# A change to a kernel

A Trainium2 kernel in raw Bass for eight cores. Each change is traced through the code before it is run; then its result is given, and at the end why.

## The inputs

From the reference program:

~~~python
D_MODEL = 1024
BATCH = 8
SEQ = 2048
DEPTH = 1
GRID_W = 64
MEM_LEN = 256
NA_HEADS = 8
NA_HEAD_DIM = 64
NA_WIDTH = NA_HEADS * NA_HEAD_DIM
NA_KH_MAX = 8
NA_KW = 16
NA_QB = 16
NA_KB = 32
HG_HEADS = 4
HG_KDIM = 128
HG_VDIM = 128
HG_QK = HG_HEADS * HG_KDIM
HG_V = HG_HEADS * HG_VDIM
HG_CHUNK = 64
MEM_HEADS = 4
MEM_HEAD_DIM = 128
MEM_WIDTH = MEM_HEADS * MEM_HEAD_DIM
N_BRANCH = 3
D_FF = 4 * D_MODEL
ALPHA = (2.0 * DEPTH) ** 0.25
BETA = (8.0 * DEPTH) ** -0.25
LN_EPS = 1e-5
RMS_EPS = 1e-6
_IN_SIZES = (NA_WIDTH, NA_WIDTH, NA_WIDTH, HG_QK, HG_V, HG_V, HG_QK, HG_QK, MEM_WIDTH, N_BRANCH * D_MODEL)
_IN_COL_SCALE = (1.0, 1.0, BETA, 1.0, BETA, 1.0, 1.0, 1.0, 1.0, 1.0)
IN_COLS = sum(_IN_SIZES)
def setup_inputs(seed: int = 0) -> dict:
    key = jax.random.key(seed)
    ks = jax.random.split(key, 20)
    f32 = jnp.float32
    nrm = lambda k, shape, s: jax.random.normal(k, shape, f32) * s
    col_scale = jnp.asarray(np.concatenate([np.full(n, s, np.float32) for n, s in zip(_IN_SIZES, _IN_COL_SCALE)]))
    mem_kv_scale = jnp.concatenate([jnp.ones((MEM_WIDTH,), f32), jnp.full((MEM_WIDTH,), BETA, f32)])
    return {
        "x": nrm(ks[0], (BATCH, SEQ, D_MODEL), 1.0),
        "mem": nrm(ks[1], (BATCH, MEM_LEN, D_MODEL), 1.0),
        "ln_emb_g": 1.0 + nrm(ks[2], (D_MODEL,), 0.02),
        "ln_emb_b": nrm(ks[3], (D_MODEL,), 0.02),
        "w_in": nrm(ks[4], (DEPTH, D_MODEL, IN_COLS), D_MODEL ** -0.5) * col_scale,
        "na_rpb": nrm(ks[5], (DEPTH, NA_HEADS, 2 * NA_KH_MAX - 1, 2 * NA_KW - 1), 0.02),
        "hg_lb_logits": nrm(ks[6], (2, DEPTH + 1, HG_QK), 0.5),
        "hg_norm_g": 1.0 + nrm(ks[7], (DEPTH, HG_V), 0.02),
        "w_mem_kv": nrm(ks[8], (DEPTH, D_MODEL, 2 * MEM_WIDTH), D_MODEL ** -0.5) * mem_kv_scale,
        "w_branch_na": nrm(ks[9], (DEPTH, NA_WIDTH, D_MODEL), BETA * NA_WIDTH ** -0.5),
        "w_branch_hg": nrm(ks[10], (DEPTH, HG_V, D_MODEL), BETA * HG_V ** -0.5),
        "w_branch_mem": nrm(ks[11], (DEPTH, MEM_WIDTH, D_MODEL), BETA * MEM_WIDTH ** -0.5),
        "w_out": nrm(ks[12], (DEPTH, D_MODEL, D_MODEL), BETA * D_MODEL ** -0.5),
        "ln1_g": 1.0 + nrm(ks[13], (DEPTH, D_MODEL), 0.02),
        "ln1_b": nrm(ks[14], (DEPTH, D_MODEL), 0.02),
        "w_ff1": nrm(ks[15], (DEPTH, D_MODEL, D_FF), BETA * D_MODEL ** -0.5),
        "w_ff2": nrm(ks[16], (DEPTH, D_FF, D_MODEL), BETA * D_FF ** -0.5),
        "ln2_g": 1.0 + nrm(ks[17], (DEPTH, D_MODEL), 0.02),
        "ln2_b": nrm(ks[18], (DEPTH, D_MODEL), 0.02),
    }
~~~

## The kernel

This version passes the check below. Parts that the changes do not touch are left out, as marked.

~~~python
import numpy as np
from contextlib import ExitStack
import concourse.bass as bass
import concourse.mybir as mybir
from concourse.bass_utils import run_bass_kernel_spmd
F32 = mybir.dt.float32
BF16 = mybir.dt.bfloat16
AF = mybir.ActivationFunctionType
ALU = mybir.AluOpType
T = 2048
D = 1024
NT = 16
ALPHA = 2.0 ** 0.25
LN_EPS = 1e-5
RMS_EPS = 1e-6
NEG = -30000.0
class Arena:
    def __init__(self, big, cap_bytes):
        self.big = big
        self.cap = cap_bytes
    def at(self, off, shape, dt):
        n = 1
        for s in shape[1:]:
            n *= s
        esz = 4 if dt == F32 else 2
        assert off % 4 == 0
        assert off + n * esz <= self.cap, (off, shape, self.cap)
        ap = self.big[:, off // 2: off // 2 + n * esz // 2]
        if dt == F32:
            ap = ap.bitcast(F32)
        if len(shape) == 3:
            ap = ap.rearrange("p (a b) -> p a b", a=shape[1])
        elif len(shape) == 4:
            ap = ap.rearrange("p (a b c) -> p a b c", a=shape[1], b=shape[2])
        if shape[0] != 128:
            ap = ap[0:shape[0]]
        return ap
class Bump:
    def __init__(self, arena, lo, hi):
        self.a = arena
        self.lo = lo
        self.hi = hi
        self.top = lo
    def alloc(self, shape, dt):
        n = 1
        for s in shape[1:]:
            n *= s
        nbytes = n * (4 if dt == F32 else 2)
        nbytes = (nbytes + 63) // 64 * 64
        off = self.top
        assert off + nbytes <= self.hi, ("arena overflow", off, nbytes, self.hi)
        self.top += nbytes
        return self.a.at(off, shape, dt)
def _na_plan():
    rs = lambda r: int(np.clip(r - 4, 0, 24))
    plan = {}
    for j in range(16):
        lo = rs(2 * j) // 2
        hi = (rs(2 * j + 1) + 7) // 2
        plan[j] = list(range(lo, hi + 1))
    return plan
# ... lines 62 to 66 left out
    c0 = np.clip(qc - 8, 0, 48)
# ... lines 68 to 76 left out
def _na_tables(rpb):
# ... lines 78 to 97 left out
    return bias, mask
def _na_offsets(j):
    plan = _na_plan()
    chunks = plan[j]
    delta0 = chunks[0] - j
    boff = (delta0 + 3) * 128
    if 2 <= j <= 13:
        assert len(chunks) == 5 and delta0 == -2
        moff = 0
    else:
        moff = 640 + {0: 0, 1: 512, 14: 1024, 15: 1536}[j]
    return chunks, boff, moff
def _hg_masks():
    s = np.arange(128)[:, None]
    t = np.arange(128)[None, :]
    same = (s // 64) == (t // 64)
    mf = (same & (s <= t)).astype(np.float32)
    mb = (same & (s >= t)).astype(np.float32)
    return mf, mb
CAP = 211968
KB = 1024
class Eng:
    def __init__(self, e):
        self.e = e
        self.held = None
        self.passed = {}
    def wait_ge(self, sem, value):
        if value <= 0 or self.passed.get(sem.name, 0) >= value:
            return
        if self.held is not None:
            self.e.wait_ge(self.held[0], self.held[1])
        self.held = (sem, value)
        self.passed[sem.name] = value
    def go(self, ins, sem=None):
        if self.held is not None:
            ins._wait_ge(self.held[0], self.held[1])
            self.held = None
        if sem is not None:
            ins.then_inc(sem, 1)
    def dma(self, out, in_, sem):
        if self.held is not None:
            self.e.wait_ge(self.held[0], self.held[1])
            self.held = None
        self.e.dma_start(out=out, in_=in_).then_inc(sem, 16)
def build_program():
    nc = bass.Bass("TRN2", target_bir_lowering=False)
    def din(name, shape):
        return nc.dram_tensor(name, list(shape), F32, kind="ExternalInput").ap()
# ... lines 146 to 165 left out
    y_d = nc.dram_tensor("y", [T, D], F32, kind="ExternalOutput").ap()
    with ExitStack() as stack:
        big = stack.enter_context(nc.sbuf_tensor("big", [128, CAP // 2], BF16))
        pp = [stack.enter_context(nc.psum_tensor(f"pp{i}", [128, 1024], F32)) for i in range(4)]
        A = Arena(big, CAP)
        pe, act, dve, pool, sp = Eng(nc.tensor), Eng(nc.scalar), Eng(nc.vector), Eng(nc.gpsimd), Eng(nc.sync)
        def bank(k):
            return pp[k // 2][:, (k % 2) * 512:(k % 2) * 512 + 512]
        def sem(name):
            return stack.enter_context(nc.semaphore(name))
        def wsrc(ap):
            return ap.rearrange("(c p) n -> p c n", p=128)
        cb = Bump(A, 0, 12 * KB)
        ident = cb.alloc([128, 128], F32)
        hgm = cb.alloc([128, 2, 128], F32)
        lbl = cb.alloc([128, 16], F32)
# ... lines 182 to 184 left out
        hgn = cb.alloc([128, 4], F32)
        identb = cb.alloc([128, 128], BF16)
        epsln = cb.alloc([128, 1], F32)
        epsrms = cb.alloc([128, 1], F32)
        lnsm = [cb.alloc([128, 32], F32) for _ in range(6)]
        rec_s = [cb.alloc([128, 8], F32) for _ in range(4)]
        scanm = cb.alloc([128, 1024], BF16)
# ... lines 192 to 195 left out
        RA, RB, RC, RD, TOP = 20 * KB, 52 * KB, 100 * KB, 132 * KB, CAP
        x0T = A.at(RA, [128, 8, T], BF16)
        NX = 8
        xs = [A.at(RB + 4 * KB * i, [128, D], F32) for i in range(NX)]
        xb = [A.at(RB + 37 * KB + 2 * KB * i, [128, D], BF16) for i in range(4)]
        y_naT = A.at(RB, [128, 4, T], BF16)
        y_hgT = A.at(RB + 16 * KB, [128, 4, T], BF16)
        y_memT = A.at(RB + 32 * KB, [128, 4, T], BF16)
        ph = Bump(A, RC, TOP)
        wbuf = [ph.alloc([128, 8, 640], BF16) for _ in range(2)]
        ph_mark = ph.top
        qT = ph.alloc([128, 4, T], BF16)
        kT = ph.alloc([128, 4, T], BF16)
        vaug = ph.alloc([128, 16, 8, 66], BF16)
        namask = ph.alloc([128, 2688], F32)
        nabias = [ph.alloc([128, 896], F32) for _ in range(2)]
        sc = [ph.alloc([128, 640], F32) for _ in range(3)]
        pT = [ph.alloc([128, 640], BF16) for _ in range(3)]
        yst = ph.alloc([128, 16, 128], F32)
        wna = [A.at(RC, [128, 8, 512], BF16), A.at(RC + 8 * KB, [128, 8, 512], BF16),
               yst.rearrange("p a b -> p (a b)").bitcast(BF16).rearrange("p (a b) -> p a b", a=8)]
        nx = Bump(A, RB + 16 * KB, RB + 48 * KB)
        Bh = [nx.alloc([128, 2688], BF16) for _ in range(4)]
        ystraw = nx.alloc([128, 16, 2, 66], F32)
        recn = lnsm[5][:, 0:32].rearrange("p (j h o) -> p j h o", j=16, h=2)
        HGQ, HGF, HGB, HGO = 0, 1, 2, 3
        hp = Bump(A, RC, TOP)
        whs = [hp.alloc([128, 8, 128], BF16) for _ in range(4)]
        whv = A.at(hp.top, [128, 8, 512], BF16)
        sogT = hp.alloc([128, T], F32)
        vh = hp.alloc([128, 16, 512], BF16)
        vblk = hp.alloc([128, 16, 256], BF16)
        q32 = hp.alloc([128, T], F32)
        sK = hp.alloc([128, T], F32)
        GI = hp.alloc([128, T], F32)
# ... lines 231 to 244 left out
        junk = hz.alloc([128, 4, 128], BF16)
        ph.top = ph_mark
        memst = [ph.alloc([128, D], F32) for _ in range(2)]
        memT = ph.alloc([128, 8, 256], BF16)
        kmT = ph.alloc([128, 4, 256], BF16)
        vma = ph.alloc([128, 2, 4, 130], BF16)
        qmT = ph.alloc([128, 4, T], BF16)
        pm = [ph.alloc([128, 8, 512], BF16) for _ in range(2)]
        ystm = [ph.alloc([128, 512], F32) for _ in range(2)]
        mergedT = A.at(RC, [128, 8, T], BF16)
        wout = A.at(RD, [128, 8, D], BF16)
# ... lines 256 to 273 left out
        NXB = 2
        x1b = [hr.alloc([128, D], BF16), A.at(148 * KB, [128, D], BF16)]
        NG, NL = 8, 3
        d_const, d_gb = sem("d_const"), sem("d_gb")
        g_eps, v_lb, a_lb, v_om = sem("g_eps"), sem("v_lb"), sem("a_lb"), sem("v_om")
        d_x0 = [sem(f"d_x0_{i}") for i in range(NX)]
        d_id, v_g0, v_x0 = sem("d_id"), sem("v_g0"), sem("v_x0")
        v_st0, v_ag0, a_sq0, v_rc0, v_nm0 = (sem(n) for n in ("v_st0", "v_ag0", "a_sq0", "v_rc0", "v_nm0"))
        a_ln0, p_tr0, a_x0T = sem("a_ln0"), sem("p_tr0"), sem("a_x0T")
        d_wna = [sem(f"d_wna{i}") for i in range(3)]
        d_mask, d_nab = sem("d_mask"), [sem("d_nab0"), sem("d_nab1")]
        g_ones, p_naw, a_nae, g_bias = sem("g_ones"), sem("p_naw"), sem("a_nae"), sem("g_bias")
        p_sc, v_sc, a_pT, p_av, a_av = (sem(n) for n in ("p_sc", "v_sc", "a_pT", "p_av", "a_av"))
        v_rcn, v_yst, p_yna, a_yna = (sem(n) for n in ("v_rcn", "v_yst", "p_yna", "a_yna"))
        d_whs, d_whv = [sem(f"d_whs{i}") for i in range(4)], sem("d_whv")
        g_scm, p_hgw, a_hge, g_idb = sem("g_scm"), sem("p_hgw"), sem("a_hge"), sem("g_idb")
        a_G, g_K, v_I, a_X, v_kt, a_E, v_qt, g_eT = (sem(n) for n in (
            "a_G", "g_K", "v_I", "a_X", "v_kt", "a_E", "v_qt", "g_eT"))
        g_vz, d_vb, p_T, a_T, p_kv, v_R, g_S = (sem(n) for n in ("g_vz", "d_vb", "p_T", "a_T", "p_kv", "v_R", "g_S"))
        p_A, v_At, p_o, a_sq, a_rl1, a_rsd, a_on, p_yT, v_y3 = (sem(n) for n in (
            "p_A", "v_At", "p_o", "a_sq", "a_rl1", "a_rsd", "a_on", "p_yT", "v_y3"))
        d_wkv, d_wmq, d_mem = [sem("d_wk"), sem("d_wv")], sem("d_wmq"), [sem("d_mem0"), sem("d_mem1")]
# ... lines 296 to 314 left out
                start_order.append(("t", 4 + r // 2))
        for tb in range(1, 4):
            for r in range(12):
                start_order.append(("p", tb, r))
                if r % 3 == 2 and tb < 3:
                    start_order.append(("t", 4 * tb + 4 + r // 3))
        na_order = [x[1:] for x in start_order if x[0] == "p"]
        def na_group(tb, r):
            return na_order.index((tb, r))
        na_heads = [(hb, h, j) for hb in range(4) for h in (2 * hb, 2 * hb + 1) for j in range(NT)]
        HV0, HV1 = 10, 6
        def hg_index(kind, h, n):
            if kind == "v":
                return 8 + n if n < HV0 else 12 + n
            if kind == HGO:
                return 28 + 16 * h + n + (4 if h < 3 else 0)
            if h == 0:
                return {HGQ: 0, HGF: 4, HGB: 8 + HV0}[kind] + n
            return 28 + 16 * (h - 1) + {HGF: 0, HGQ: 8, HGB: 12}[kind] + n
# ... lines 334 to 336 left out
        def hg_slot(i):
            b = (7 - i) // 2 if i < 8 else (i - 8) // 2
            return b, (i - (6 - 2 * b) if i < 8 else 2 + i - (8 + 2 * b))
        def hg_cols(ap, b):
            return ap.rearrange("p (s n) -> p s n", s=8)[:, 3 - b:5 + b:2 * b + 1, :]
        def half_of(d, j):
            return j if d == 0 else 1 - j
        def H2(ap, hv):
            return ap[:, hv * 1024:(hv + 1) * 1024]
        def Q(ap, qr):
            return ap[:, qr * 512:(qr + 1) * 512]
        def resid_at(n):
            if n in (30, 31):
                return n - 23
            return n // 4 if n % 4 == 2 and n < 28 else None
        tail_order = []
        for i in range(NT + 2):
# ... lines 354 to 381 left out
        def lncol(slot, c, n=1):
            return lnsm[slot][:, c:c + n]
        def sp_program():
# ... lines 385 to 396 left out
            for h in range(8):
                sp.wait_ge(g_bias, 5 * (h - 1))
                sp.dma(nabias[h % 2], nab_d[h], d_nab[h % 2])
            for h in range(4):
# ... lines 401 to 414 left out
            for i in range(NT):
# ... lines 416 to 420 left out
                if i == 9:
                    sp.dma(g1, lnp_d[2:3, :].to_broadcast([128, D]), d_g1)
                    sp.dma(b1, lnp_d[3:4, :].to_broadcast([128, D]), d_g1)
                sp.dma(x1[i], x_d[i * 128:(i + 1) * 128, :], d_x1[i])
            sp.wait_ge(v_r3, 16)
            sp.dma(g2, lnp_d[4:5, :].to_broadcast([128, D]), d_g2)
            sp.dma(b2, lnp_d[5:6, :].to_broadcast([128, D]), d_g2)
            for i in range(NT):
                sp.wait_ge(v_out, i + 1)
                sp.dma(y_d[i * 128:(i + 1) * 128, :], x1[i], d_y)
            sp.e.wait_ge(d_y, 16 * NT)
        def pool_program():
# ... lines 433 to 435 left out
            for blk in (2, 0, 1):
                if blk == 0:
                    pool.wait_ge(d_id, 16)
                    pool.go(e.tensor_copy(out=identb, in_=ident), g_idb)
                pool.dma(wna[blk].rearrange("p c n -> p (c n)"), w_na_d[blk], d_wna[blk])
            pool.go(e.memset(vaug[:, :, :, 64:66], 1.0), g_ones)
            pool.wait_ge(v_x0, 16)
            pool.wait_ge(p_tr0, 16)
            pool.wait_ge(d_mask, 16)
            for h in range(8):
                pool.wait_ge(d_nab[h % 2], 16 * (h // 2 + 1))
                pool.wait_ge(v_sc, 16 * (h - 3))
                if h >= 2:
                    pool.wait_ge(p_sc, 16 * (h - 2) + 2)
                for (m0, m1, b0) in ((0, 640, 128), (640, 1152, 384), (1152, 1664, 256), (1664, 2176, 128),
                                     (2176, 2688, 0)):
                    pool.go(e.tensor_tensor(out=Bh[h % 4][:, m0:m1], in0=namask[:, m0:m1],
                                            in1=nabias[h % 2][:, b0:b0 + (m1 - m0)], op=ALU.add), g_bias)
            pool.wait_ge(p_naw, 48)
            for kind in (HGQ, HGF):
                pool.dma(whs[kind].rearrange("p c n -> p (c n)"), w_hgs_d[0, kind], d_whs[kind])
            pool.dma(whv.rearrange("p c n -> p (c n)"), w_hgv_d, d_whv)
            for kind in (HGB, HGO):
                pool.dma(whs[kind].rearrange("p c n -> p (c n)"), w_hgs_d[0, kind], d_whs[kind])
            def load_w(kind, h):
                pool.wait_ge(p_hgw, hg_index(kind, h - 1, 3) + 1)
                pool.dma(whs[kind].rearrange("p c n -> p (c n)"), w_hgs_d[h, kind], d_whs[kind])
            def hg_K(h, d, qr):
                pool.wait_ge(a_G, 4 * (2 * h + d) + qr + 1)
                pool.wait_ge(v_om, 2)
                pool.go(e.tensor_scalar(out=Q(sK, qr), in0=Q(sK, qr), scalar1=nomv[:, d * 4 + h:d * 4 + h + 1],
                                        scalar2=omv[:, d * 4 + h:d * 4 + h + 1], op0=ALU.mult, op1=ALU.add), g_K)
            def hg_eT(h, d):
                pool.wait_ge(a_E, 2 * (2 * h + d) + 2)
                pool.wait_ge(g_S, 16 * (h - 1))
                ends = GI.rearrange("p (c s) -> p c s", c=32)
                src = ends[:, :, 63:64] if d == 0 else ends[:, ::-1, 0:1]
                pool.go(e.tensor_copy(out=eT[h % 2][d].rearrange("p (c o) -> p c o", o=1), in_=src), g_eT)
            pool.wait_ge(p_yna, 16)
            pool.wait_ge(a_yna, 16)
            pool.wait_ge(v_yst, 4)
            pool.go(e.memset(scanm, 1.0), g_scm)
            pool.wait_ge(g_scm, 1)
            pool.go(e.memset(scanm.rearrange("p (c s) -> p c s", c=16)[:, :, 0:1], 0.0), g_scm)
            pool.go(e.memset(vblk, 0.0), g_vz)
            for qr in range(4):
                hg_K(0, 0, qr)
            hg_eT(0, 0)
            for qr in range(4):
                hg_K(0, 1, qr)
            hg_eT(0, 1)
            for h in range(4):
                if h >= 1 and h < 3:
                    load_w(HGB, h + 1)
                    load_w(HGQ, h + 1)
# ... lines 491 to 494 left out
                for k in range(8):
                    n = 4 if k < 7 else 3
                    for d in range(2):
# ... lines 498 to 500 left out
                        pool.go(e.tensor_tensor(out=Sbf[d][:, 4 * k + 1:4 * k + 1 + n, :], in0=Rr[d][:, r0:r0 + n, :],
                                                in1=eT[h % 2][d][:, 4 * k:4 * k + n].unsqueeze(2).to_broadcast([128, n, 128]),
                                                op=ALU.mult), g_S)
                    if h + 1 < 4 and k in (4, 5):
                        hg_K(h + 1, 0, 2 * (k - 4))
                        hg_K(h + 1, 0, 2 * (k - 4) + 1)
# ... lines 507 to 543 left out
            def load_w1(g):
                pool.dma(w1[g % 2], wsrc(w_ff1_d[:, g * 512:(g + 1) * 512]), d_w1[g % 2])
            def load_w2(g):
                pool.dma(w2[g % 3], wsrc(w_ff2_d[g * 512:(g + 1) * 512, :]), d_w2[g % 3])
# ... lines 548 to 562 left out
        def pe_program():
            e = nc.tensor
            def x0_T(i):
                bk = bank(6 + i % 2).bitcast(BF16)
                pe.wait_ge(g_idb, 1)
                pe.wait_ge(v_x0, i + 1)
                pe.wait_ge(a_x0T, i - 1)
                for kc in range(8):
                    pe.go(e.transpose(out=bk[:, kc * 128:(kc + 1) * 128], in_=xb[i % 4][:, kc * 128:(kc + 1) * 128],
                                      identity=identb), p_tr0 if kc == 7 else None)
            def na_proj(tb, r):
                g = na_group(tb, r)
# ... lines 575 to 588 left out
                if x[0] == "t":
                    x0_T(x[1])
                else:
                    na_proj(x[1], x[2])
            pe.wait_ge(a_nae, 48)
            pe.wait_ge(g_ones, 1)
            def scores(u):
                hb, h, j = na_heads[u]
                po = (h % 2) * 64
                chunks = _na_offsets(j)[0]
                pe.wait_ge(v_sc, u - 2)
                for ci, c in enumerate(chunks):
                    pe.go(e.matmul(out=pp[u % 3][:, ci * 128:(ci + 1) * 128],
                                   lhsT=kT[po:po + 64, hb, c * 128:(c + 1) * 128],
                                   rhs=qT[po:po + 64, hb, j * 128:(j + 1) * 128], start=True, stop=True),
                          p_sc if ci == len(chunks) - 1 else None)
            def weighted(u):
                hb, h, j = na_heads[u]
                chunks = _na_offsets(j)[0]
                pe.wait_ge(a_pT, u + 1)
                pe.wait_ge(a_av, u - 1)
                pe.wait_ge(a_yna, 4 * hb)
                for ci, c in enumerate(chunks):
                    pe.go(e.matmul(out=bank(6 + u % 2)[:, 0:66], lhsT=pT[u % 3][:, ci * 128:(ci + 1) * 128],
                                   rhs=vaug[:, c, h, :], start=(ci == 0), stop=(ci == len(chunks) - 1)),
                          p_av if ci == len(chunks) - 1 else None)
            for hb in range(4):
                u0 = 32 * hb
                for u in range(u0, u0 + 34):
                    if u < u0 + 32:
                        scores(u)
                    if u >= u0 + 2:
                        weighted(u - 2)
                for j4 in range(4):
                    n = 4 * hb + j4
                    bk = bank(6 + n % 2)
                    pe.wait_ge(v_yst, hb + 1)
                    pe.wait_ge(a_yna, n - 1)
                    for q in range(4):
                        pe.go(e.transpose(out=bk[:, q * 128:(q + 1) * 128], in_=yst[:, j4 * 4 + q, :], identity=ident),
                              p_yna if q == 3 else None)
            pe.wait_ge(a_yna, 16)
            def hg_proj(kind, h, n):
                G = hg_index(kind, h, n)
                bk = bank(G % 3)
                pe.wait_ge(a_hge, G - 2)
                if kind == "v":
                    pe.wait_ge(d_whv, 16)
                else:
                    pe.wait_ge(d_whs[kind], 16 * (h + 1))
                for kc in range(8):
                    if kind == "v":
                        m = e.matmul(out=bk, lhsT=x0T[:, kc, n * 128:(n + 1) * 128], rhs=whv[:, kc, :],
                                     start=(kc == 0), stop=(kc == 7))
                    else:
                        m = e.matmul(out=bk, lhsT=whs[kind][:, kc, :], rhs=x0T[:, kc, n * 512:(n + 1) * 512],
                                     start=(kc == 0), stop=(kc == 7))
                    pe.go(m, p_hgw if kc == 7 else None)
            def hg_T(h, b):
                if b == 1 and h >= 1:
                    pe.wait_ge(v_y3, 4 * h)
                elif b >= 1:
# ... lines 651 to 657 left out
                for s in range(4):
                    for d in range(2):
                        i = 4 * b + s if d == 0 else 15 - 4 * b - s
                        pe.go(e.transpose(out=bk[:, (2 * s + d) * 128:(2 * s + d + 1) * 128],
                                          in_=kt[h % 2][d][:, i * 128:(i + 1) * 128], identity=identb),
                              p_T if s == 3 and d == 1 else None)
            def hg_KV(h, n):
                pe.wait_ge(a_T, 4 * h + n // 4 + 1)
                pe.wait_ge(d_vb, 32 * (h + 1))
                if n < 2:
                    pe.wait_ge(v_At, 8 * h)
                else:
                    pe.wait_ge(v_R, 62 * h + 4 * (n - 1))
                for d in range(2):
                    i = n if d == 0 else 15 - n
                    pe.go(e.matmul(out=bank(3 + n % 2)[:, d * 256:(d + 1) * 256],
                                   lhsT=ktok[(n // 4) % 2][:, 2 * (n % 4) + d, :], rhs=vblk[:, i, :], start=True, stop=True),
                          p_kv if d == 1 else None)
# ... lines 676 to 708 left out
            def hg_yT(h, b):
                pe.wait_ge(a_on, 4 * h + b + 1)
                if b == 0:
                    pe.wait_ge(a_T, 4 * h + 4)
                elif b == 3 and h + 1 < 4:
                    pe.wait_ge(a_T, 4 * (h + 1) + 1)
                else:
                    pe.wait_ge(v_y3, 4 * h + b)
                for q in range(4):
                    pe.go(e.transpose(out=bank(5)[:, q * 128:(q + 1) * 128], in_=on[:, q, :], identity=ident),
                          p_yT if q == 3 else None)
# ... lines 720 to 877 left out
        def act_program():
            e = nc.scalar
            def copy(out, in_, s, func=AF.Copy, scale=1.0):
                act.go(e.activation(out=out, in_=in_, func=func, scale=scale), s)
            act.wait_ge(g_eps, 2)
            def ln0_sqrt(i):
                act.wait_ge(v_ag0, i + 1)
                act.go(e.activation(out=lnst[:, i, 2:3], in_=lnst[:, i, 1:2], func=AF.Sqrt, bias=epsln[:, 0:1],
                                    scale=1.0), a_sq0)
            def x0_evict(i):
                act.wait_ge(p_tr0, i + 1)
                copy(x0T[:, :, i * 128:(i + 1) * 128], bank(6 + i % 2).bitcast(BF16).rearrange("p (a b) -> p a b", a=8),
                     a_x0T)
            def na_evict(tb, r):
                g = na_group(tb, r)
                act.wait_ge(p_naw, g + 1)
                bk = bank(g % 6)
                if r < 8:
                    copy((qT if r < 4 else kT)[:, r % 4, tb * 512:(tb + 1) * 512], bk, a_nae,
                         scale=(0.125 if r < 4 else 1.0))
                else:
                    copy(vaug[:, 4 * tb + r - 8, :, 0:64], bk.rearrange("p (h d) -> p h d", h=8), a_nae)
            ln0_sqrt(0)
            for x in start_order:
                if x[0] == "t":
                    if x[1] + 1 < NT:
                        ln0_sqrt(x[1] + 1)
                    x0_evict(x[1])
                else:
                    na_evict(x[1], x[2])
            act.wait_ge(v_lb, 1)
            act.go(e.activation(out=lbv, in_=lbv, func=AF.Sigmoid), a_lb)
            for hb in range(4):
                u0 = 32 * hb
                for u in range(u0, u0 + 34):
                    if u < u0 + 32:
                        n = len(_na_offsets(na_heads[u][2])[0])
                        act.wait_ge(v_sc, u + 1)
                        act.wait_ge(p_av, u - 2)
                        copy(pT[u % 3][:, 0:n * 128], sc[u % 3][:, 0:n * 128], a_pT, func=AF.Exp)
                    if u >= u0 + 2:
                        k = u - 2
                        act.wait_ge(p_av, k + 1)
                        act.wait_ge(v_yst, hb)
                        copy(ystraw[:, na_heads[k][2], na_heads[k][1] % 2, :], bank(6 + k % 2)[:, 0:66], a_av)
                for j4 in range(4):
                    n = 4 * hb + j4
                    act.wait_ge(p_yna, n + 1)
                    copy(y_naT[:, hb, j4 * 512:(j4 + 1) * 512], bank(6 + n % 2), a_yna)
            def hg_evict(kind, h, n):
                G = hg_index(kind, h, n)
                act.wait_ge(p_hgw, G + 1)
                bk = bank(G % 3)
                if kind == "v":
                    copy(vh[:, n, :], bk, a_hge)
                elif kind == HGQ:
                    act.wait_ge(v_qt, 4 * h)
                    copy(Q(q32, n), bk, a_hge, func=AF.Silu)
                elif kind == HGO:
                    act.wait_ge(v_y3, 4 * h)
                    copy(Q(sogT, n), bk, a_hge, func=AF.Silu)
                else:
                    act.wait_ge(v_kt, 2 * (2 * h + (kind == HGB)))
                    copy(Q(sK, n), bk, a_hge, func=AF.Sigmoid)
            def hg_G(h, d, qr):
                col = d * 4 + h
                act.wait_ge(a_hge, hg_index(HGF if d == 0 else HGB, h, qr) + 1)
                act.wait_ge(v_om, 1)
                act.wait_ge(a_lb, 1)
                act.wait_ge(v_qt, 2 * (2 * h + d))
                act.wait_ge(g_eT, 2 * h + d)
                act.go(e.activation(out=Q(GI, qr), in_=Q(sK, qr), func=AF.Ln, bias=lbv[:, col:col + 1],
                                    scale=omv[:, col:col + 1]), a_G)
            def hg_X(h, d, j):
                n = 2 * (2 * h + d) + j
                act.wait_ge(v_I, n + 1)
                act.wait_ge(v_kt, n)
                copy(Xh, H2(GI, half_of(d, j)), a_X, func=AF.Exp, scale=-1.0)
            def hg_E(h, d, j):
                act.wait_ge(v_I, 2 * (2 * h + d) + j + 1)
                copy(H2(GI, half_of(d, j)), H2(GI, half_of(d, j)), a_E, func=AF.Exp)
            def hg_ktok(h, b):
                act.wait_ge(p_T, 4 * h + b + 1)
                act.wait_ge(p_kv, 16 * h + 4 * (b - 1))
                copy(ktok[b % 2].rearrange("p a n -> p (a n)"), bank(5).bitcast(BF16), a_T)
            def hg_norm(h, b):
                B = 4 * h + b
# ... lines 965 to 1067 left out
            def relu(x):
                n = tail_cnt[x]
                act.wait_ge(p_f, n)
                act.wait_ge(v_h, n - 2)
                copy(rl[n % 2], bank(tail_bank[x]), a_rl, func=AF.Relu)
            def x1_evict(i):
                act.wait_ge(p_tr1, i + 1)
                copy(x1T[:, :, i * 128:(i + 1) * 128],
                     bank(tail_bank[("t", i)]).bitcast(BF16).rearrange("p (a b) -> p a b", a=8), a_x1T)
# ... lines 1077 to 1099 left out
        def dve_program():
            e = nc.vector
            def tt(out, in0, in1, op, s):
                dve.go(e.tensor_tensor(out=out, in0=in0, in1=in1, op=op), s)
            def ln_stats(src, slot, s_st, s_ag, n):
                dve.go(e.bn_stats(out=lncol(slot, 0, 6), in_=src[:, 0:512]))
                dve.go(e.bn_stats(out=lncol(slot, 6, 6), in_=src[:, 512:1024]), s_st)
                dve.wait_ge(s_st, n + 1)
                dve.go(e.bn_aggr(out=lncol(slot, 12, 2), in_=lncol(slot, 0, 12)), s_ag)
            def ln_scale(slot, rstd, nmr, s_sq, s_rc, s_nm, n):
                dve.wait_ge(s_sq, n + 1)
                dve.go(e.reciprocal(out=rstd, in_=lncol(slot, 14)), s_rc)
                dve.wait_ge(s_rc, n + 1)
                dve.go(e.tensor_scalar(out=nmr, in0=lncol(slot, 12), scalar1=rstd, scalar2=-1.0, op0=ALU.mult,
                                       op1=ALU.mult), s_nm)
            for i in range(NT):
                x, st = xs[i % NX], lnst[:, i, :]
# ... lines 1117 to 1122 left out
                dve.wait_ge(d_gb, 32)
                dve.go(e.scalar_tensor_tensor(out=x, in0=x, scalar=st[:, 0:1], in1=gbuf, op0=ALU.subtract, op1=ALU.mult),
                       v_g0)
                dve.wait_ge(a_sq0, i + 1)
                dve.go(e.reciprocal(out=st[:, 3:4], in_=st[:, 2:3]), v_rc0)
                dve.wait_ge(v_g0, i + 1)
                dve.wait_ge(v_rc0, i + 1)
                dve.wait_ge(p_tr0, i - 3)
                dve.go(e.scalar_tensor_tensor(out=xb[i % 4], in0=x, scalar=st[:, 3:4], in1=bbuf, op0=ALU.mult, op1=ALU.add),
                       v_x0)
            lbl3 = lbl.rearrange("p (d s h) -> p d s h", d=2, s=2)
            dve.wait_ge(d_const, 64)
            tt(lbv.rearrange("p (d h) -> p d h", d=2), lbl3[:, :, 0, :], lbl3[:, :, 1, :], ALU.subtract, v_lb)
            for hb in range(4):
                for u in range(32 * hb, 32 * hb + 32):
                    _, h, j = na_heads[u]
                    chunks, boff, moff = _na_offsets(j)
                    n = len(chunks) * 128
                    dve.wait_ge(p_sc, u + 1)
                    dve.wait_ge(g_bias, 5 * (h + 1))
                    dve.wait_ge(a_pT, u - 2)
                    tt(sc[u % 3][:, 0:n], pp[u % 3][:, 0:n], Bh[h % 4][:, moff:moff + n], ALU.add, v_sc)
                dve.wait_ge(a_av, 32 * (hb + 1))
                dve.go(e.reciprocal(out=recn, in_=ystraw[:, :, :, 64:65]), v_rcn)
                dve.wait_ge(v_rcn, hb + 1)
                dve.wait_ge(p_yna, 4 * hb)
                tt(yst.rearrange("p j (h d) -> p j h d", h=2), ystraw[:, :, :, 0:64], recn.to_broadcast([128, 16, 2, 64]),
                   ALU.mult, v_yst)
            dve.wait_ge(a_yna, 16)
            dve.wait_ge(a_lb, 1)
            dve.go(e.tensor_scalar(out=omv, in0=lbv, scalar1=-1.0, scalar2=1.0, op0=ALU.mult, op1=ALU.add), v_om)
            dve.go(e.tensor_scalar(out=nomv, in0=lbv, scalar1=1.0, scalar2=-1.0, op0=ALU.mult, op1=ALU.add), v_om)
            dve.wait_ge(g_scm, 2)
            def hg_scan(h, d, j):
                hv = half_of(d, j)
                for q in range(2):
                    dve.wait_ge(a_G, 4 * (2 * h + d) + (2 * hv + q + 1 if d == 0 else 4))
                    x = GI[:, hv * 1024 + q * 512:hv * 1024 + q * 512 + 512]
                    if d == 1:
                        x = x[:, ::-1]
                    dve.go(e.tensor_tensor_scan(out=x, data0=scanm[:, 0:512], data1=x, initial=0.0, op0=ALU.mult,
                                                op1=ALU.add), v_I if q == 1 else None)
            def hg_kt(h, d, j):
                hv = half_of(d, j)
                dve.wait_ge(a_X, 2 * (2 * h + d) + j + 1)
                dve.wait_ge(g_K, 4 * (2 * h + d) + (2 * hv + 2))
                tt(H2(kt[h % 2][d], hv), H2(sK, hv), Xh, ALU.mult, v_kt)
            def hg_qt(h, d, j):
                hv = half_of(d, j)
                dve.wait_ge(a_E, 2 * (2 * h + d) + j + 1)
                dve.wait_ge(a_hge, hg_index(HGQ, h, 2 * hv + 1) + 1)
                dve.wait_ge(p_o, 8 * (h - 1))
                tt(H2(qt[h % 2][d], hv), H2(q32, hv), H2(GI, hv), ALU.mult, v_qt)
            def hg_states(h, n):
                for si in range(2):
# ... lines 1178 to 1193 left out
            def hg_mask(h, m):
                dve.wait_ge(p_A, 8 * h + m + 1)
                dve.wait_ge(p_o, 8 * h + m - 1)
                dve.go(e.tensor_tensor(out=At[m % 2].rearrange("p s d n -> p s (d n)"),
                                       in0=bank(3 + m % 2).rearrange("p (s n) -> p s n", s=2),
                                       in1=hgm.rearrange("p a n -> p (a n)").unsqueeze(1).to_broadcast([128, 2, 256]),
                                       op=ALU.mult), v_At)
            def hg_y(h, b):
                dve.wait_ge(p_yT, 4 * h + b + 1)
                dve.wait_ge(a_hge, hg_index(HGO, h, 3) + 1)
                dve.go(e.scalar_tensor_tensor(out=hg_cols(y_hgT[:, h, :], b),
                                              in0=bank(5).rearrange("p (s n) -> p s n", s=2), scalar=hgn[:, h:h + 1],
                                              in1=hg_cols(sogT, b), op0=ALU.mult, op1=ALU.mult), v_y3)
# ... lines 1207 to 1248 left out
            def resid(k):
                dve.wait_ge(a_gs, 2)
                dve.wait_ge(d_x1[k], 16)
                dve.go(e.scalar_tensor_tensor(out=x1[k], in0=x1[k], scalar=lnst[:, k, 0:1], in1=gbuf, op0=ALU.subtract,
                                              op1=ALU.mult), v_rg)
                dve.wait_ge(v_rg, k + 1)
                dve.go(e.scalar_tensor_tensor(out=x1[k], in0=x1[k], scalar=lnst[:, k, 3:4], in1=bbuf, op0=ALU.mult,
                                              op1=ALU.add), v_r3)
            def ln_apply(i, g, b, s_ag, s_sq, s_rc, s_g, s_out):
                c = lnsm[i % 6]
                dve.wait_ge(s_ag, i + 1)
                dve.go(e.scalar_tensor_tensor(out=x1[i], in0=x1[i], scalar=c[:, 12:13], in1=g, op0=ALU.subtract,
                                              op1=ALU.mult), s_g)
                dve.wait_ge(s_sq, i + 1)
                dve.go(e.reciprocal(out=c[:, 15:16], in_=c[:, 14:15]), s_rc)
                dve.wait_ge(s_g, i + 1)
                dve.wait_ge(s_rc, i + 1)
                dve.go(e.scalar_tensor_tensor(out=x1[i], in0=x1[i], scalar=c[:, 15:16], in1=b, op0=ALU.mult, op1=ALU.add),
                       s_out)
# ... lines 1268 to 1280 left out
            def square(x):
                n = tail_cnt[x]
                _, g, fb, tb = x
                dve.wait_ge(a_rl, n)
                if g >= 3:
                    dve.wait_ge(p_y, 32 * (g - 2))
                tt(hT[g % 3][:, fb, tb * 512:(tb + 1) * 512], bank(tail_bank[x]), rl[n % 2], ALU.mult, v_h)
            def add_y(x):
                n = tail_cnt[x]
                _, g, i, hf = x
                xa = x1[i][:, hf * 512:(hf + 1) * 512]
                bk = bank(tail_bank[x])
                dve.wait_ge(p_y, n)
                if g == 0:
                    dve.go(e.scalar_tensor_tensor(out=xa, in0=xa, scalar=ALPHA, in1=bk, op0=ALU.mult, op1=ALU.add), v_y)
                else:
                    dve.wait_ge(v_y, n - 32)
                    tt(xa, bk, xa, ALU.add, v_y)
# ... lines 1299 to 1336 left out
_PROG = {}
# ... lines 1338 to 1391 left out
~~~

## The check

Each version is built for the chip and then run in the instruction-level simulator with its race detector on. The run must end, and the outputs must be finite and agree with the reference within bounds. A version can fail by a data race, a semaphore race, a deadlock, NaN or inf, wrong values, a read of memory that it has not written, or a refusal by the build. The simulator fills memory that was never written with NaN and refuses most reads of bytes that still belong to an earlier tile.

## Change 1, to the kernel above

~~~diff
--- before.py
+++ after.py
@@ -209,15 +209,14 @@
         vaug = ph.alloc([128, 16, 8, 66], BF16)
         namask = ph.alloc([128, 2688], F32)
         nabias = [ph.alloc([128, 896], F32) for _ in range(2)]
-        sc = [ph.alloc([128, 640], F32) for _ in range(3)]
+        yb = [ph.alloc([128, 256], BF16) for _ in range(2)]
+        rcn = [ph.alloc([128, 4], F32) for _ in range(2)]
         pT = [ph.alloc([128, 640], BF16) for _ in range(3)]
         yst = ph.alloc([128, 16, 128], F32)
         wna = [A.at(RC, [128, 8, 512], BF16), A.at(RC + 8 * KB, [128, 8, 512], BF16),
                yst.rearrange("p a b -> p (a b)").bitcast(BF16).rearrange("p (a b) -> p a b", a=8)]
         nx = Bump(A, RB + 16 * KB, RB + 48 * KB)
         Bh = [nx.alloc([128, 2688], BF16) for _ in range(4)]
-        ystraw = nx.alloc([128, 16, 2, 66], F32)
-        recn = lnsm[5][:, 0:32].rearrange("p (j h o) -> p j h o", j=16, h=2)
         HGQ, HGF, HGB, HGO = 0, 1, 2, 3
         hp = Bump(A, RC, TOP)
         whs = [hp.alloc([128, 8, 128], BF16) for _ in range(4)]
@@ -283,7 +282,7 @@
         d_wna = [sem(f"d_wna{i}") for i in range(3)]
         d_mask, d_nab = sem("d_mask"), [sem("d_nab0"), sem("d_nab1")]
         g_ones, p_naw, a_nae, g_bias = sem("g_ones"), sem("p_naw"), sem("a_nae"), sem("g_bias")
-        p_sc, v_sc, a_pT, p_av, a_av = (sem(n) for n in ("p_sc", "v_sc", "a_pT", "p_av", "a_av"))
+        p_sc, a_pT, p_av = (sem(n) for n in ("p_sc", "a_pT", "p_av"))
         v_rcn, v_yst, p_yna, a_yna = (sem(n) for n in ("v_rcn", "v_yst", "p_yna", "a_yna"))
         d_whs, d_whv = [sem(f"d_whs{i}") for i in range(4)], sem("d_whv")
         g_scm, p_hgw, a_hge, g_idb = sem("g_scm"), sem("p_hgw"), sem("a_hge"), sem("g_idb")
@@ -321,7 +320,7 @@
         na_order = [x[1:] for x in start_order if x[0] == "p"]
         def na_group(tb, r):
             return na_order.index((tb, r))
-        na_heads = [(hb, h, j) for hb in range(4) for h in (2 * hb, 2 * hb + 1) for j in range(NT)]
+        na_heads = [(hb, h, j) for hb in range(4) for j in range(NT) for h in (2 * hb, 2 * hb + 1)]
         HV0, HV1 = 10, 6
         def hg_index(kind, h, n):
             if kind == "v":
@@ -444,9 +443,8 @@
             pool.wait_ge(d_mask, 16)
             for h in range(8):
                 pool.wait_ge(d_nab[h % 2], 16 * (h // 2 + 1))
-                pool.wait_ge(v_sc, 16 * (h - 3))
-                if h >= 2:
-                    pool.wait_ge(p_sc, 16 * (h - 2) + 2)
+                if h >= 4:
+                    pool.wait_ge(p_sc, 32 * ((h - 4) // 2 + 1))
                 for (m0, m1, b0) in ((0, 640, 128), (640, 1152, 384), (1152, 1664, 256), (1664, 2176, 128),
                                      (2176, 2688, 0)):
                     pool.go(e.tensor_tensor(out=Bh[h % 4][:, m0:m1], in0=namask[:, m0:m1],
@@ -471,9 +469,9 @@
                 ends = GI.rearrange("p (c s) -> p c s", c=32)
                 src = ends[:, :, 63:64] if d == 0 else ends[:, ::-1, 0:1]
                 pool.go(e.tensor_copy(out=eT[h % 2][d].rearrange("p (c o) -> p c o", o=1), in_=src), g_eT)
-            pool.wait_ge(p_yna, 16)
-            pool.wait_ge(a_yna, 16)
-            pool.wait_ge(v_yst, 4)
+            pool.wait_ge(p_yna, 32)
+            pool.wait_ge(a_yna, 32)
+            pool.wait_ge(v_yst, 32)
             pool.go(e.memset(scanm, 1.0), g_scm)
             pool.wait_ge(g_scm, 1)
             pool.go(e.memset(scanm.rearrange("p (c s) -> p c s", c=16)[:, :, 0:1], 0.0), g_scm)
@@ -595,39 +593,43 @@
             def scores(u):
                 hb, h, j = na_heads[u]
                 po = (h % 2) * 64
-                chunks = _na_offsets(j)[0]
-                pe.wait_ge(v_sc, u - 2)
+                chunks, _, moff = _na_offsets(j)
+                n = len(chunks) * 128
+                pe.wait_ge(a_pT, u - 2)
+                pe.wait_ge(g_bias, 5 * (h + 1))
+                for c0 in range(0, n, 512):
+                    c1 = min(n, c0 + 512)
+                    pe.go(e.matmul(out=pp[u % 3][:, c0:c1], lhsT=identb, rhs=Bh[h % 4][:, moff + c0:moff + c1], start=True,
+                                   stop=False))
                 for ci, c in enumerate(chunks):
                     pe.go(e.matmul(out=pp[u % 3][:, ci * 128:(ci + 1) * 128],
                                    lhsT=kT[po:po + 64, hb, c * 128:(c + 1) * 128],
-                                   rhs=qT[po:po + 64, hb, j * 128:(j + 1) * 128], start=True, stop=True),
+                                   rhs=qT[po:po + 64, hb, j * 128:(j + 1) * 128], start=False, stop=(ci >= 3)),
                           p_sc if ci == len(chunks) - 1 else None)
             def weighted(u):
                 hb, h, j = na_heads[u]
                 chunks = _na_offsets(j)[0]
                 pe.wait_ge(a_pT, u + 1)
-                pe.wait_ge(a_av, u - 1)
-                pe.wait_ge(a_yna, 4 * hb)
+                pe.wait_ge(a_yna, u // 4 - 1)
                 for ci, c in enumerate(chunks):
-                    pe.go(e.matmul(out=bank(6 + u % 2)[:, 0:66], lhsT=pT[u % 3][:, ci * 128:(ci + 1) * 128],
+                    pe.go(e.matmul(out=bank(6 + (u // 4) % 2)[:, (u % 4) * 66:(u % 4) * 66 + 66],
+                                   lhsT=pT[u % 3][:, ci * 128:(ci + 1) * 128],
                                    rhs=vaug[:, c, h, :], start=(ci == 0), stop=(ci == len(chunks) - 1)),
                           p_av if ci == len(chunks) - 1 else None)
-            for hb in range(4):
-                u0 = 32 * hb
-                for u in range(u0, u0 + 34):
-                    if u < u0 + 32:
-                        scores(u)
-                    if u >= u0 + 2:
-                        weighted(u - 2)
-                for j4 in range(4):
-                    n = 4 * hb + j4
-                    bk = bank(6 + n % 2)
-                    pe.wait_ge(v_yst, hb + 1)
-                    pe.wait_ge(a_yna, n - 1)
-                    for q in range(4):
-                        pe.go(e.transpose(out=bk[:, q * 128:(q + 1) * 128], in_=yst[:, j4 * 4 + q, :], identity=ident),
-                              p_yna if q == 3 else None)
-            pe.wait_ge(a_yna, 16)
+            def y_T(b):
+                pe.wait_ge(v_yst, b + 1)
+                for q in range(2):
+                    pe.go(e.transpose(out=bank(6 + b % 2).bitcast(BF16)[:, 768 + q * 128:896 + q * 128],
+                                      in_=yb[b % 2][:, q * 128:(q + 1) * 128], identity=identb), p_yna if q == 1 else None)
+            for u in range(128 + 4):
+                if u < 128:
+                    scores(u)
+                if 2 <= u < 130:
+                    weighted(u - 2)
+                if u >= 6 and u % 4 == 2:
+                    y_T((u - 6) // 4)
+            y_T(31)
+            pe.wait_ge(a_yna, 32)
             def hg_proj(kind, h, n):
                 G = hg_index(kind, h, n)
                 bk = bank(G % 3)
@@ -907,23 +909,18 @@
                     na_evict(x[1], x[2])
             act.wait_ge(v_lb, 1)
             act.go(e.activation(out=lbv, in_=lbv, func=AF.Sigmoid), a_lb)
-            for hb in range(4):
-                u0 = 32 * hb
-                for u in range(u0, u0 + 34):
-                    if u < u0 + 32:
-                        n = len(_na_offsets(na_heads[u][2])[0])
-                        act.wait_ge(v_sc, u + 1)
-                        act.wait_ge(p_av, u - 2)
-                        copy(pT[u % 3][:, 0:n * 128], sc[u % 3][:, 0:n * 128], a_pT, func=AF.Exp)
-                    if u >= u0 + 2:
-                        k = u - 2
-                        act.wait_ge(p_av, k + 1)
-                        act.wait_ge(v_yst, hb)
-                        copy(ystraw[:, na_heads[k][2], na_heads[k][1] % 2, :], bank(6 + k % 2)[:, 0:66], a_av)
-                for j4 in range(4):
-                    n = 4 * hb + j4
-                    act.wait_ge(p_yna, n + 1)
-                    copy(y_naT[:, hb, j4 * 512:(j4 + 1) * 512], bank(6 + n % 2), a_yna)
+            def y_evict(b):
+                hb, _, j = na_heads[4 * b]
+                act.wait_ge(p_yna, b + 1)
+                copy(y_naT[:, hb, j * 128:(j + 2) * 128], bank(6 + b % 2).bitcast(BF16)[:, 768:1024], a_yna)
+            for u in range(128):
+                n = len(_na_offsets(na_heads[u][2])[0])
+                act.wait_ge(p_sc, u + 1)
+                act.wait_ge(p_av, u - 2)
+                copy(pT[u % 3][:, 0:n * 128], pp[u % 3][:, 0:n * 128], a_pT, func=AF.Exp)
+                if u >= 7 and u % 4 == 3:
+                    y_evict((u - 7) // 4)
+            y_evict(31)
             def hg_evict(kind, h, n):
                 G = hg_index(kind, h, n)
                 act.wait_ge(p_hgw, G + 1)
@@ -1133,22 +1130,15 @@
             lbl3 = lbl.rearrange("p (d s h) -> p d s h", d=2, s=2)
             dve.wait_ge(d_const, 64)
             tt(lbv.rearrange("p (d h) -> p d h", d=2), lbl3[:, :, 0, :], lbl3[:, :, 1, :], ALU.subtract, v_lb)
-            for hb in range(4):
-                for u in range(32 * hb, 32 * hb + 32):
-                    _, h, j = na_heads[u]
-                    chunks, boff, moff = _na_offsets(j)
-                    n = len(chunks) * 128
-                    dve.wait_ge(p_sc, u + 1)
-                    dve.wait_ge(g_bias, 5 * (h + 1))
-                    dve.wait_ge(a_pT, u - 2)
-                    tt(sc[u % 3][:, 0:n], pp[u % 3][:, 0:n], Bh[h % 4][:, moff:moff + n], ALU.add, v_sc)
-                dve.wait_ge(a_av, 32 * (hb + 1))
-                dve.go(e.reciprocal(out=recn, in_=ystraw[:, :, :, 64:65]), v_rcn)
-                dve.wait_ge(v_rcn, hb + 1)
-                dve.wait_ge(p_yna, 4 * hb)
-                tt(yst.rearrange("p j (h d) -> p j h d", h=2), ystraw[:, :, :, 0:64], recn.to_broadcast([128, 16, 2, 64]),
-                   ALU.mult, v_yst)
-            dve.wait_ge(a_yna, 16)
+            for b in range(32):
+                av = bank(6 + b % 2)[:, 0:264].rearrange("p (u d) -> p u d", u=4)
+                dve.wait_ge(p_av, 4 * b + 4)
+                dve.go(e.reciprocal(out=rcn[b % 2].unsqueeze(2), in_=av[:, :, 64:65]), v_rcn)
+                dve.wait_ge(v_rcn, b + 1)
+                dve.wait_ge(p_yna, b - 1)
+                tt(yb[b % 2].rearrange("p (u d) -> p u d", u=4), av[:, :, 0:64],
+                   rcn[b % 2].unsqueeze(2).to_broadcast([128, 4, 64]), ALU.mult, v_yst)
+            dve.wait_ge(a_yna, 32)
             dve.wait_ge(a_lb, 1)
             dve.go(e.tensor_scalar(out=omv, in0=lbv, scalar1=-1.0, scalar2=1.0, op0=ALU.mult, op1=ALU.add), v_om)
             dve.go(e.tensor_scalar(out=nomv, in0=lbv, scalar1=1.0, scalar2=-1.0, op0=ALU.mult, op1=ALU.add), v_om)
~~~

### Trace

1. The hunks in order.
 - Allocations: `sc` (3 × 2560 B), `ystraw` and `recn` go. `yb` (2 × 512 B) and `rcn` (2 × 64 B padded) arrive. `pT` and `yst` move down.
 - Semaphores: `v_sc` and `a_av` go.
 - `na_heads`: now ordered hb, j, h, so heads alternate at each u.
 - Pool bias loop: waits on `p_sc` for h ≥ 4. The later Pool waits become 32.
 - PE: bias is added by an `identb` matmul in `scores`. `weighted` packs four units into bank 6+(u//4)%2. `y_T` uses bf16 columns 768:1024 of the same bank. The loop is new.
 - ACT: Exp reads PSUM, and `y_evict` is new.
 - DVE: 32 blocks of reciprocal and multiply into `yb`. Its last wait is `a_yna` 32.

2. Space: 7680 B go and 1152 B arrive in `ph`, and `nx` shrinks. `Bh` takes 4 × 5376 = 21504 B, from RB+16 KiB to RB+37 KiB. No overflow.

3. Order and `Bh` reuse. u=0 is (0,0,0), u=1 is (0,1,0), u=32 is (1,2,0). `h % 4` is 0, 1, 2, 3 for hb 0 and 1. Pool rewrites slots 0 and 1 for h=4,5 after `32 * ((h - 4) // 2 + 1)` = 32, when hb 0's scores are done. For h=6,7 it waits for 64, when hb 1's are done. The first read, u=0, waits `g_bias` 5 and u=1 waits 10. PE at u=64 needs `g_bias` 25, and Pool needs `p_sc` 32 for that, so there is no cycle.

4. Does the bias matmul keep the sums? For 5 chunks, c0=0 writes columns 0:512 and c0=512 writes 512:640, one bank each, both `start=True`. The Trainium skill's PSUM page says `first_mm` clears the bits of that bank and that a later matmul without it adds where the bit is set. The bias matmul sets the bit on exactly the columns that the scores add to. `identb.T @ Bh` is `Bh` itself, both bf16. For 4 chunks only the first bank is used. `stop=(ci >= 3)` closes the last matmul in each bank, and the same page says `last_mm` has no effect. Correct.

5. Is `pp[u % 3]` reused safely? `scores(u)` waits `a_pT` u−2, so Exp of unit u−3 has finished: u=3 waits 1, u=64 waits 62, u=127 waits 125. The projection banks are clear after `a_nae` 48. ACT reads `pp[u % 3]` after `p_sc` u+1. `pT[u % 3]` is rewritten after `p_av` u−2, which covers `weighted(u-3)`. Ordered.

6. `weighted` in one bank: units 0 to 3 write columns 0:66, 66:132, 132:198 and 198:264. Each group's `start` clears the bits of the whole bank, but the earlier groups are complete and their data stay. Block 2 (u=8) reuses bank 6 and waits `a_yna` 1, which is `y_evict(0)`. Block 31 (u=124) waits 30, which is `y_evict(29)`, the last user of bank 7. Good.

7. DVE block b waits `p_av` 4b+4. PE writes that bank again only in `y_T(b)`, after `v_yst` b+1. The reciprocal's view is [128,4,1] on both sides. The multiply takes one PSUM input and one SBUF input, with a bf16 result in SBUF. That is legal. `rcn[b % 2]` is rewritten after `p_av` 4b+4, which lies behind `a_yna` b−1, and so behind the multiply of b−2. `yb[b % 2]` waits `p_yna` b−1, so `y_T(b-2)` has read it.

8. Layout: block b holds (j,h0), (j,h1), (j+1,h0), (j+1,h1). Hence `yb` columns 0:128 are token block j and 128:256 are j+1. `y_evict` puts them at `j * 128:(j + 2) * 128`. Transposed columns 768:1024 in bf16 are fp32 columns 384:512, beyond 264. Each 128-wide unit-step run is even and aligned, so the transpose's paired writes land right.

9. Loop by hand for `y_T`: the condition is `u >= 6 and u % 4 == 2` in `range(128 + 4)`, so u runs to 131.
 - u=6 gives `y_T(0)`; u=10 gives `y_T(1)`.
 - u=66 gives `y_T(15)`; u=126 gives `y_T(30)`.
 - u=130 passes too: 130 % 4 = 2, and (130−6)//4 = 31. So `y_T(31)` runs inside the loop.
 - After the loop the code runs `y_T(31)` again.

 PE therefore issues 33 calls, and `p_yna` ends at 33. ACT's `y_evict` runs at u=7 (block 0) to u=127 (block 30), then once as `y_evict(31)`: 32 in all.

10. What orders the second `y_T(31)` against `y_evict(31)`? Its only wait is `pe.wait_ge(v_yst, 32)`, already passed, so the `Eng` wrapper emits no wait at all. ACT's `y_evict(31)` starts on `p_yna` 32, raised by the first call's second transpose. It reads bank 7, bf16 columns 768:1024. The second call writes the same columns of bank 7 next on PE, and `pe.wait_ge(a_yna, 32)` stands only after it. Neither ACT waits for 33 nor does PE wait for the eviction.

 The values rewritten are identical, but the accesses are a TensorE write and a ScalarE read of one bank, on all four quadrants. The PSUM page names that pairing as a collision, with wrong data for the reader.

11. Other effects of the extra call: Pool's wait `p_yna` 32 also does not cover its read of `yb[1]`, but Pool also waits `a_yna` 32, which does not order that read either. The printed Pool writes there, `scanm` and `vblk`, lie elsewhere: `vblk` spans RC+32 to RC+40 KiB, while `yb` lies past `qT` and `kT`, beyond RC+52 KiB. Later `hp` buffers are partly left out. No wait needs `p_yna` to be exactly 32, so the extra count hangs nothing.

12. Deadlock check: `weighted(8)` at PE u=10 needs `y_evict(0)`, which follows Exp(7) on ACT and `y_T(0)` at PE u=6; both come earlier. The end needs `a_yna` 32, reachable from `p_yna` 32. It runs to the end.

13. Weighing: arithmetic, bias, waits and slots hold throughout the steady state. The one fault is the doubled `y_T(31)`, whose second write to bank 7 is unordered with ACT's last eviction. Values would likely agree, so the detector is what should meet it. A small chance remains that nothing is reported. The forecast is a data race on PSUM bank 7.

Verdict before the run: it fails with a data race (chance of passing: 6 in 100).

### Result

The version failed with a data race.

~~~text
PsumBankConflict: PSUM bank conflict (core 0): Activation READ(pp3) and the earlier PE WRITE(pp3) both use PSUM bank 7, partitions 0-31, and nothing orders them: the earlier instruction is PE instruction #2018 and engine Activation is only synchronized with PE instructions through #2016.
Prior Instruction I-2586 :  PE Matmult out=[dt.bfloat16@pp3_set+1920:[[2048, 128], [1, 128]]] in=[dt.bfloat16@big_set+928:[[105984, 128], [1, 128]], dt.bfloat16@big_set+95616:[[105984, 128], [1, 128]]] start_tensor_calc=True stop_tensor_calc=True is_transpose=True tile_size=(128, 128) tile_position=(0, 0)  update:S[p_yna]++1
Current Instruction I-8538 : ACT Activation wait:S[p_yna]>=32 out=[dt.bfloat16@big_set+34560:[[105984, 128], [1, 256]]] in=[dt.bfloat16@pp3_set+1792:[[2048, 128], [1, 256]], 0, 1, 0] func=ActivationFunctionType.Copy  update:S[a_yna]++1
~~~

## Trying a fix

Steps 9 and 10 found this fault. PE #2018, I-2586, is the last transpose of the second `y_T(31)`; #2016 is the last of the first call, which raises `p_yna` to the 32 that I-8538, `y_evict(31)`, waits for. The repair is to drop the call that stands after the loop.

~~~diff
--- before.py
+++ after.py
@@ -629,5 +629,4 @@
                 if u >= 6 and u % 4 == 2:
                     y_T((u - 6) // 4)
-            y_T(31)
             pe.wait_ge(a_yna, 32)
             def hg_proj(kind, h, n):
~~~

With one call per block, `p_yna` ends at 32 and PE issues nothing on bank 7 between the transposes of block 31 and `a_yna` 32, so nothing is left to meet `y_evict(31)`. The loop still reaches u=130, after `weighted(127)` at u=129, so all 32 blocks are transposed. The risk is a second fault hidden behind this one, in left-out lines that still count the old semaphores or in moved buffers under `hp`; it weighs moderately. Chance of passing: 82 in 100.

The patched version passed the check.

The pass confirms the cause for the simulator: one `y_T` call per block, 32 against 32 evictions. The patch cures the fault by removing a redundant write. It adds no wait and gives up no overlap and no other part of the change. The forecast's worry about left-out lines was a guess, which the pass did not bear out. The patched version was not run on a chip. Ending the loop at `range(128 + 2)` and keeping the call after it would also leave one call per block; that version was not run.

## Why change 1 failed

The deciding rule is on the Trainium skill's PSUM page: TensorE and ScalarE may not access one bank and quadrant at the same time, so something has to order them, even where the bytes rewritten are equal.

Before the change, 16 transpose groups met 16 evictions, and `pe.wait_ge(a_yna, n - 1)` kept each group from the third on behind the eviction of the group two before it, the last one that had used its bank. `v_yst` ordered it behind the copies into `ystraw`.

A run on a chip could go wrong if the accesses overlap: the page measured error 1004 and wrong data for the reader.

The trace in hindsight. Steps 9 and 10 decided it, by running the loop's condition to u=130 and then asking what orders the surplus call.

Step 11's remark on later `hp` buffers rested on left-out lines, as it said.

The pass of the patched version bears out, for the simulator, the bias accumulation of step 4, the packed groups of step 6, and the waits of steps 3, 5 and 12. The trace named no second fault, and the run showed none.

To carry over. When a software-pipelined loop gains a drain call after it, run the loop's condition at its last trips and count producer calls against consumer calls. A surplus call whose wait has already passed can write unordered with the last reader, unless something else orders the two.
